# A change to a kernel

A Trainium2 kernel in Tile. Each change is traced through the code before it is run; then its result is given, and at the end why.

## The inputs

From the reference program:

~~~python
D_MODEL = 1024
BATCH = 1
SEQ = 1024
DEPTH = 1
D_MIX = 1024
HG_HEADS = 4
HG_KDIM = 128
HG_VDIM = 128
HG_WIDTH = HG_HEADS * HG_VDIM
HG_CHUNK = 64
SW_HEADS = 4
SW_HDIM = 64
SW_WIDTH = SW_HEADS * SW_HDIM
SW_PATTERNS = ((128, 1), (512, 4), (2048, 16))
SW_BLOCK = 128
RK_HEADS = 4
RK_HDIM = 64
RK_WIDTH = RK_HEADS * RK_HDIM
RK_DECAY_LORA = 64
RK_AAA_LORA = 64
RK_MV_LORA = 32
RK_GATE_LORA = 128
RK_GN_EPS = 64e-5
HG_IN = 4 * HG_WIDTH
SW_IN = 3 * SW_WIDTH
RK_IN = 3 * RK_WIDTH + RK_DECAY_LORA + RK_AAA_LORA + RK_GATE_LORA
N_IN = HG_IN + SW_IN + RK_IN
D_FF = 2816
CONV_W = 3
PLE_DIM = 256
NORM_EPS = 1e-6
kernel_name = 'hymba_style_hgrn2_dilated_rwkv7_hybrid'
~~~

The reference program's inputs, by name, type and shape:

~~~text
x: float32 [1, 1024, 1024]
p: float32 [1, 1, 1024, 256]
w_in: float32 [1, 1024, 3840]
w_out: float32 [1, 1024, 1024]
norm_mix_g: float32 [1, 1024]
norm_ffn_g: float32 [1, 1024]
norm_ple_g: float32 [1, 1024]
final_norm_g: float32 [1024]
hgrn_lower_bounds: float32 [1, 512]
hgrn_gnorm_g: float32 [1, 512]
rwkv_mu: float32 [1, 1024]
rwkv_w0: float32 [1, 256]
rwkv_w2: float32 [1, 64, 256]
rwkv_a0: float32 [1, 256]
rwkv_a2: float32 [1, 64, 256]
rwkv_g2: float32 [1, 128, 256]
rwkv_k_k: float32 [1, 256]
rwkv_k_a: float32 [1, 256]
rwkv_r_k: float32 [1, 4, 64]
rwkv_ln_w: float32 [1, 256]
rwkv_ln_b: float32 [1, 256]
rwkv_v0: float32 [0, 256]
rwkv_v1: float32 [0, 256, 32]
rwkv_v2: float32 [0, 32, 256]
ffn_up: float32 [1, 1024, 5632]
ffn_conv_w: float32 [1, 3, 5632]
ffn_conv_b: float32 [1, 5632]
ffn_down: float32 [1, 2816, 1024]
ple_proj: float32 [1, 256, 1024]
ple_gate: float32 [1, 1024, 1024]
~~~

## The kernel

This version passes the check below. Parts that the changes do not touch are left out, as marked.

~~~python
import math
from contextlib import ExitStack
from itertools import chain
import numpy as np
import concourse.bass as bass
import concourse.tile as tile
from concourse import mybir
F32 = mybir.dt.float32
F32R = mybir.dt.float32r
U8 = mybir.dt.uint8
AF = mybir.ActivationFunctionType
ALU = mybir.AluOpType
AX = mybir.AxisListType
PSUM = bass.MemoryType.PSUM
P = 128
T = 1024
HT = 512
ND = 8
# ... lines 19 to 37 left out
    same = (pp // 64) == (ff // 64)
# ... lines 39 to 55 left out
def interleave(order, streams):
    live = dict(streams)
    while live:
        for s in order:
            if s in live and next(live[s], STOP) is STOP:
                del live[s]
def handover(a, b, steps=14):
# ... lines 63 to 65 left out
    for i, _ in enumerate(b):
# ... lines 67 to 71 left out
class Trunk:
# ... lines 73 to 77 left out
    def nm(self, s):
        self.uid += 1
        return f"{s}_{self.uid}"
    def load_w(self, src):
        nc = self.nc
        raw = self.wpool.tile([P, 1024], F32, tag="wraw", name=self.nm("wraw"), bufs=2)
        nc.sync.dma_start(raw, src)
        return self.split_w(raw)
    WB = 6
    def split2(self, src, eng):
        nc = self.nc
        hi = self.wpool.tile([P, HT], F32R, tag="whi", name=self.nm("whi"), bufs=self.WB)
        self.cast = nc.scalar.copy(hi, src).ins
        lo = self.wpool.tile([P, HT], F32R, tag="wlo", name=self.nm("wlo"), bufs=self.WB)
        eng.tensor_tensor(lo, src, hi.bitcast(F32), ALU.subtract)
        return hi, lo
    def split_w(self, raw):
        parts = []
        for b in (0, 1):
            self.uid += 1
            parts.append(self.split2(raw[:, b * HT:(b + 1) * HT], self.nc.gpsimd if self.uid % 2 else self.nc.vector))
        def w(k):
            hi, lo = parts[k // 4]
            s = slice((k % 4) * P, (k % 4 + 1) * P)
            return hi[:, s], lo[:, s]
        return w
    def mm3(self, ps, w, x, first, last, halves=(0, 1)):
# ... lines 105 to 112 left out
    def dense(self, ps, w, X, ks, halves=(0, 1)):
        ks = list(range(ks)) if isinstance(ks, int) else ks
        for k in ks:
            self.mm3(ps, w(k), X[k], k == ks[0], k == ks[-1], halves)
    def xall(self):
        X = [({}, {}) for _ in range(ND)]
        for h in (1, 0):
            for k in range(ND):
                X[k][0][h] = self.xpool[h].tile([P, HT], F32R, tag=f"xh{k}", name=self.nm("xh"), bufs=1)
                X[k][1][h] = self.xpool[h].tile([P, HT], F32R, tag=f"xl{k}", name=self.nm("xl"), bufs=1)
        return X
    def split_x(self, dst, hf, src, alt=0):
        nc = self.nc
        hi, lo = dst
        nc.scalar.copy(hi[hf], src)
        eng = nc.gpsimd if alt else nc.vector
        eng.tensor_tensor(lo[hf], src, hi[hf].bitcast(F32), ALU.subtract)
    def rstd_bcast(self, acc, scale, eps, mxp):
        nc = self.nc
        ps, pb = mxp if isinstance(mxp, (tuple, list)) else (mxp.tile([P, n], F32, tag="mx", name=self.nm("ps_ss")) for n in (4, HT))
        return self.rstd_spread(self.rstd(ps, (acc,), scale, eps), pb)
    def rstd(self, ps, accs, scale=1.0 / 1024, eps=EPS, wait=False):
        steps = self.rstd_steps(ps, accs, scale, eps)
        return steps if wait else list(steps)[-1]
    def rstd_steps(self, ps, accs, scale, eps):
        nc = self.nc
        for i, acc in enumerate(accs):
# ... lines 140 to 145 left out
            if i == 0:
                r = self.spool.tile([P, n], F32, tag="rst", name=self.nm("rst"), bufs=2)
                nc.vector.tensor_scalar(r, pi, scale, eps, ALU.mult, ALU.add)
            else:
                nc.vector.scalar_tensor_tensor(r, pi, scale, r, ALU.mult, ALU.add)
# ... lines 151 to 153 left out
    def rstd_spread(self, r2, pb):
        nc = self.nc
        for tb in range(r2.shape[1]):
            nc.tensor.matmul(pb[:, tb * P:(tb + 1) * P], r2[:, tb:tb + 1].broadcast_to([P, P]), self.ident,
                             start=True, stop=True, is_transpose=True)
        return pb
    def spread2(self, pb, r, n):
        for tb in range(n):
            for h in (0, 1):
                self.nc.tensor.matmul(pb[64 * h:64 * h + 64, tb * P:(tb + 1) * P],
                                      r[:, 2 * tb + h:2 * tb + h + 1].broadcast_to([P, 64]), self.ident,
                                      start=True, stop=True)
    def sq_acc(self, acc, src, first):
        nc = self.nc
        if first:
            nc.scalar.activation(acc, src, AF.Square)
        else:
            t = self.spool.tile([P, HT], F32, tag="sqt", name=self.nm("sqt"), bufs=2)
            nc.scalar.activation(t, src, AF.Square)
            nc.vector.tensor_tensor(acc, acc, t, ALU.add)
    def norm_apply(self, pb, h, g0, hf, X, pool=None):
        nc = self.nc
        for k in range(ND):
            t = (pool or self.spool).tile([P, HT], F32, tag="sqt", name=self.nm("nrm"), bufs=4 if pool else 2)
            nc.vector.scalar_tensor_tensor(t, h(k), self.par[:, g0 + k:g0 + k + 1], pb, ALU.mult, ALU.mult)
            self.split_x(X[k], hf, t, alt=k % 2)
    def build(self):
        tc, nc = self.tc, self.nc
        with ExitStack() as st:
# ... lines 183 to 194 left out
            with tc.tile_pool(name="keep", bufs=1) as keep:
# ... lines 196 to 204 left out
            self.pxp = emb.enter_context(self.pool("px", side="right"))
# ... lines 206 to 219 left out
    def pool(self, name, **kw):
        return self.tc.tile_pool(name=name, reuse_waits="tile", **{"bufs": 1, **kw})
    def slot(self, s):
        return self.slots.tile([P, T], F32, tag="slot", name=self.nm(s), bufs=self.NSLOT)
    def setup(self):
# ... lines 225 to 228 left out
        self.ident = self.cst[:, CC_ID:CC_ID + P]
        self.bone = self.cst[:, CC_BONE:CC_BONE + P]
        self.msk = self.cst[:, CC_MSK:CC_MSK + P].rearrange("p (m i) -> p m i", i=64)
        self.id64 = self.cst[:, CC_I64:CC_I64 + 64]
# ... lines 233 to 254 left out
    def proj(self, j):
        ps = self.early.pop(j, None)
        if ps is None:
            w = self.load_w(self.a["w_in"][j])
            ps = self.dps.tile([P, T], F32, tag="dp", name=self.nm("dp"))
            self.dense({0: ps[:, :HT], 1: ps[:, HT:]}, w, self.X, ND)
        return ps
    def scale(self, ps, r):
        self.nc.vector.tensor_tensor(ps, ps, r, ALU.mult)
    def phase_mix(self):
        nc, tc = self.nc, self.tc
        self.mix_norm()
        with tc.tile_pool(name="slots", bufs=1) as slots:
            self.slots, self.NSLOT = slots, 8
# ... lines 269 to 272 left out
        with tc.tile_pool(name="hg", bufs=1) as slots, tc.tile_pool(name="sw", bufs=1) as sp:
            self.slots, self.NSLOT = slots, 11
# ... lines 275 to 285 left out
    def mix_norm(self):
        nc = self.nc
        X = self.xall()
        self.X = X
        self.R = self.keep.tile([P, T], F32, name="rstd")
        g = self.par[:, PC_MIX:PC_MIX + ND]
        halves = [slice(hf * HT, (hf + 1) * HT) for hf in (0, 1)]
        self.ps0 = ExitStack()
        ps0 = self.ps0.enter_context(self.pool("ps0", space=PSUM))
        with self.tc.tile_pool(name="st", bufs=1) as sp:
# ... lines 296 to 299 left out
            xT = self.a["xT"].rearrange("(a two) p t -> a p two t", two=2)
            raws = {}
            for hf, sl in enumerate(halves):
# ... lines 303 to 310 left out
            for hf, sl in enumerate(halves):
                acc = sp.tile([P, HT], F32, tag="sacc", name=self.nm("acc"), bufs=2)
                for k in range(ND):
                    x = xs[hf][k // 2][:, k % 2, :]
                    hi, lo = X[k][0][hf], X[k][1][hf]
                    nc.scalar.activation(hi, x, AF.Copy, scale=g[:, k:k + 1])
                    nc.vector.scalar_tensor_tensor(lo, x, g[:, k:k + 1], hi.bitcast(F32), ALU.mult, ALU.subtract)
                    for j in (0, 1):
                        self.mm3({hf: self.early[j][:, sl]}, w[j](k), X[k], k == 0, k == ND - 1, (hf,))
# ... lines 320 to 328 left out
                self.dense({hf: self.early[2][:, sl]}, w[2], X, ND, halves=(hf,))
    def project_rest(self, js):
        nc = self.nc
        w = None
        for i, j in enumerate(js):
# ... lines 334 to 336 left out
            for k in range(ND):
                self.mm3({0: ps[:, :HT], 1: ps[:, HT:]}, w(k), self.X[k], k == 0, k == ND - 1)
# ... lines 339 to 354 left out
    def finish(self, kind, dst, src, r):
        if kind == 2:
            self.nc.vector.tensor_tensor(dst, src, r, ALU.mult)
        else:
            self.scale(src, r)
            self.nc.scalar.activation(dst, src, AF.Sigmoid)
        if kind in (1, 3):
            self.nc.vector.tensor_tensor(dst, dst, src, ALU.mult)
    def project_late(self, js):
        nc = self.nc
        for j in js:
# ... lines 366 to 370 left out
            for hf in (0, 1):
                ps = self.mxp.tile([P, HT], F32, tag="mx", name=self.nm("zp"))
                self.dense({hf: ps}, w, self.X, ND, halves=(hf,))
                dst = slice((hf ^ turn) * HT, ((hf ^ turn) + 1) * HT)
# ... lines 375 to 387 left out
    def mix_in(self, j, ti, name, slot=None):
        nc = self.nc
        ps = self.proj(j)
        self.scale(ps, self.R)
        t = (slot or self.slot)(name)
        nc.scalar.activation(t, ps, AF.Copy, scale=self.omm[:, ti:ti + 1])
        nc.vector.scalar_tensor_tensor(t[:, 1:], ps[:, :T - 1], self.par[:, PC_MU + ti:PC_MU + ti + 1],
                                       t[:, 1:], ALU.mult, ALU.add)
        return t
    def rwkv(self):
        nc, tc = self.nc, self.tc
        lt = self.mix_in(0, 6, "lora")
        nc.scalar.activation(lt[0:64, :], lt[0:64, :], AF.Tanh)
        sg = self.mix_in(1, 7, "sg")
        nc.scalar.activation(sg, sg, AF.Sigmoid)
        self.z = {}
        js = iter((*range(8, 16), 24, 25, 26, 16, 17, 20, 21, 19, 23, 27, 28, 29, 18, 22))
        for p in (0, 1):
            d = {}
            with tc.tile_pool(name=f"pre{p}", bufs=1) as tp:
                self.rwkv_prep(p, tp, lt, d)
                self.rwkv_inverse(p, tp, d)
            lead, n = self.FILL[p]
            fill = self.project_rest([next(js) for _ in range(n)])
            for _ in range(8 * lead):
                next(fill)
            with tc.tile_pool(name=f"rk{p}", bufs=1) as rp:
                self.rwkv_main(p, rp, sg, d, fill)
            self.rwkv_norm(p, sg, d, 1, fill)
            for _ in fill:
                pass
        self.rest = list(js)
    FILL = (5, 10), (4, 8)
    def rwkv_prep(self, p, tp, lt, d):
        nc, par = self.nc, self.par
        def tr(name):
            return tp.tile([P, T], F32, tag="tr", name=self.nm(name), bufs=8)
        def col(c):
            return par[:, c + p:c + p + 1]
        k = self.mix_in(2 + 3 * p, 2 + p, "k", tr)
        if p == 0:
            self.load_masks(tp)
            self.ps0.close()
            self.mxp = self.psm.enter_context(self.pool("mx", bufs=4, space=PSUM))
        mxp = self.mxp
        sq = tr("kksq")
        nc.scalar.activation(sq, k, AF.Square, scale=col(PC_KK))
        pss = mxp.tile([P, 16], F32, tag="mx", name=self.nm("kks"))
        for tb in range(8):
            nc.tensor.matmul(pss[:, 2 * tb:2 * tb + 2], sq[:, tb * P:(tb + 1) * P], self.bone2, start=True, stop=True)
        r1 = self.spool.tile([P, 16], F32, tag="kr1", name=self.nm("kr1"), bufs=1)
        nc.vector.tensor_scalar(r1, pss, 1e-24, None, ALU.max)
        r2 = self.spool.tile([P, 16], F32, tag="kr2", name=self.nm("kr2"), bufs=1)
        nc.gpsimd.tensor_tensor(r2, r1, self.mhalf, ALU.pow)
        w, a = tr("w"), tr("a")
        for hf in (0, 1):
            sl = slice(hf * HT, (hf + 1) * HT)
            ps = mxp.tile([P, HT], F32, tag="mx", name=self.nm("lo"))
            nc.tensor.matmul(ps, par[0:64, PC_LORA + p * P:PC_LORA + (p + 1) * P], lt[0:64, sl], start=True, stop=True)
            nc.scalar.activation(w[:, sl], ps, AF.Sigmoid, bias=col(PC_W0))
            ps = mxp.tile([P, HT], F32, tag="mx", name=self.nm("lo"))
            nc.tensor.matmul(ps, par[64:128, PC_LORA + p * P:PC_LORA + (p + 1) * P], lt[64:128, sl], start=True, stop=True)
            nc.scalar.activation(a[:, sl], ps, AF.Sigmoid, bias=col(PC_A0))
        nc.scalar.activation(w, w, AF.Exp, scale=-EXP_M05)
        dz = tr("dz")
        w3 = w.rearrange("p (c i) -> p c i", i=64)
        dz3 = dz.rearrange("p (c i) -> p c i", i=64)
        nc.gpsimd.memset(dz, 0.0)
        nc.vector.tensor_copy(dz3[:, :, 0:1], w3[:, :, 0:1])
        nc.vector.memset(w3[:, :, 0:1], 0.0)
        gam = tr("gam")
        nc.vector.tensor_tensor_scan(gam, w, dz, 0.0, ALU.mult, ALU.add)
        ig = tr("ig")
        for hf in (0, 1):
            nc.vector.reciprocal(ig[:, hf * HT:(hf + 1) * HT], gam[:, hf * HT:(hf + 1) * HT])
        ai = tr("ai")
        nc.vector.tensor_tensor(ai, a, ig, ALU.mult)
        r = self.mix_in(3 + 3 * p, 0 + p, "r", tr)
        kkn = tr("kkn")
        for hf in (0, 1):
            sl = slice(hf * HT, (hf + 1) * HT)
# ... lines 469 to 489 stand in the diff
        bv = self.slot("bv")
        prod = tr("prod")
        nc.vector.scalar_tensor_tensor(prod, r, col(PC_RK), k, ALU.mult, ALU.mult)
        for hf in (0, 1):
            sl = slice(hf * HT, (hf + 1) * HT)
            pb = mxp.tile([P, HT], F32, tag="mx", name=self.nm("bon"))
            nc.tensor.matmul(pb, self.bone, prod[:, sl], start=True, stop=True)
# ... lines 497 to 502 stand in the diff
        sc = self.slot("sc")
        sc3 = sc.rearrange("p (c i) -> p c i", i=64)
# ... lines 505 to 513 stand in the diff
        nc = self.nc
        zs = self.zpool.tile([P, T], F32, tag=f"scz{p}", name=f"scz{p}")
        nc.sync.dma_start(zs, d["sc"].rearrange("p c i -> p (c i)"))
        At = tp.tile([64, 32, 32], F32, tag="tr", name=self.nm("At"), bufs=8)
        z4 = zs.rearrange("(h b j) (u c i) -> h b c u j i", h=2, b=2, c=2, i=32)
        for h in (0, 1):
            for b in (0, 1):
                o = (2 * h + b) * 16
                (nc.sync, nc.scalar)[b].dma_start(At[o:o + 16], z4[h, b, b])
        Tb = tp.tile([64, 32, 32], F32, tag="tr", name=self.nm("Tb"), bufs=8)
        nc.gpsimd.memset(Tb, 0.0)
        nc.gpsimd.memset(Tb.rearrange("p a b -> p (a b)")[:, 0:1024:33], 1.0)
        tmp = tp.tile([64, 1024], F32, tag="tr", name=self.nm("Tt"), bufs=8)
        for j in range(31):
            n, m = 31 - j, j + 1
            t3 = tmp[:, :n * m].rearrange("p (a b) -> p a b", b=m)
            nc.vector.tensor_tensor(t3, At[:, j, j + 1:].unsqueeze(2).broadcast_to([64, n, m]),
                                    Tb[:, j, 0:m].unsqueeze(1).broadcast_to([64, n, m]), ALU.mult)
            nc.vector.tensor_tensor(Tb[:, j + 1:, 0:m], Tb[:, j + 1:, 0:m], t3, ALU.add)
        Ub = tp.tile([64, 32, 32], F32, tag="tr", name=self.nm("Ub"), bufs=8)
        nc.vector.tensor_copy(Ub, Tb.rearrange("p i c -> p c i"))
        for nm, t, q in (("T", Tb, nc.sync), ("U", Ub, nc.scalar)):
            z = self.zpool.tile([64, T], F32, tag=f"{nm}z{p}", name=f"{nm}z{p}")
            q.dma_start(z, t.rearrange("p i c -> p (i c)"))
            z4 = z.rearrange("(o u) (i c) -> o i u c", o=4, c=32)
            if nm == "T":
                d["T"] = c = self.slots.tile([P, 16, 32], F32, tag="rk_T", name=self.nm("Tc"), bufs=1)
                for o in range(4):
                    q.dma_start(c[32 * o:32 * o + 32], z4[o])
            else:
                d["U"] = c = self.slots.tile([P, 16, 2, 32], F32, tag="rk_U", name=self.nm("Uc"), bufs=1)
                nc.gpsimd.memset(c, 0.0)
                for o in range(4):
                    q.dma_start(c[32 * o:32 * o + 32, :, o % 2, :], z4[o])
    def rwkv_main(self, p, rp, sg, d, fill):
        y = self.slot("y")
        d.update(y=y, y3=y.rearrange("p (c v) -> p c v", v=64), S=None)
        live = [self.rwkv_join(rp, d)]
        for slot in range(22):
            if slot % 4 == 0 and slot < 16:
                live.append(self.rwkv_group(slot // 4, rp, d))
            if slot == 15:
                live.append(self.rwkv_norm_steps(p, sg, d, 0))
            live = [s for s in live if next(s, STOP) is not STOP]
            next(fill, None)
    def rwkv_join(self, rp, d):
        nc, T1, U = self.nc, d["T"], d["U"]
        py = self.mxp.tile([P, 16, 32], F32, tag="mx", name=self.nm("py"))
        for c in range(16):
            for lo, hi in self.HALVES:
                nc.tensor.matmul(py[hi, c, :], d["sc"][lo, c, 32:64], T1[lo, c, :], start=True, stop=True)
        Y = rp.tile([P, 16, 32], F32, name=self.nm("Y"))
        for _, hi in self.HALVES:
            nc.scalar.copy(Y[hi], py[hi])
        yield
        pu = self.mxp.tile([P, 16, 32], F32, tag="mx", name=self.nm("pu"))
        for c in range(16):
            for lo, hi in self.HALVES:
                nc.tensor.matmul(pu[lo, c, :], Y[hi, c, :], U[hi, c, 1, :], start=True, stop=True)
        for lo, _ in self.HALVES:
            nc.scalar.copy(U[lo, :, 1, :], pu[lo])
        d["U64"] = U.rearrange("p c b i -> p c (b i)")
        yield
    HALVES = tuple((slice(a, a + 32), slice(a + 32, a + 64)) for a in (0, 64))
    def rwkv_norm(self, p, sg, d, hf, fill):
        for _ in self.rwkv_norm_steps(p, sg, d, hf):
            for _ in range(6):
                next(fill, None)
    def rwkv_norm_steps(self, p, sg, d, hf):
        nc, mxp, par = self.nc, self.mxp, self.par
        y, y3 = d["y"], d["y3"]
        def col(c):
            return par[:, c + p:c + p + 1]
        sl, cs = slice(hf * HT, (hf + 1) * HT), slice(8 * hf, 8 * hf + 8)
        y, y3 = y[:, sl], y3[:, cs, :]
        if hf == 0:
            d["o"] = self.keep.tile([P, T], F32, tag="oc", name=self.nm("oc"), bufs=2)
        o = d["o"][:, sl]
        mean = self.spool.tile([P, 8], F32, tag="kr1", name=self.nm("gnm"), bufs=1)
        nc.vector.tensor_reduce(mean, y3, AX.X, ALU.add)
        nc.vector.tensor_scalar(mean, mean, 1.0 / 64, None, ALU.mult)
        nc.vector.tensor_tensor(y3, y3, mean.unsqueeze(2).broadcast_to([P, 8, 64]), ALU.subtract)
        nc.scalar.activation(o, y, AF.Square)
        var = self.spool.tile([P, 8], F32, tag="kr2", name=self.nm("gnv"), bufs=1)
        nc.vector.tensor_reduce(var, o.rearrange("p (c v) -> p c v", v=64), AX.X, ALU.add)
        nc.vector.tensor_scalar(var, var, 1.0 / 64, GN_EPS, ALU.mult, ALU.add)
        rs = self.spool.tile([P, 8], F32, tag="kr3", name=self.nm("gnr"), bufs=1)
        nc.gpsimd.tensor_tensor(rs, var, self.mhalf[:, :8], ALU.pow)
        nc.vector.tensor_tensor(y3, y3, rs.unsqueeze(2).broadcast_to([P, 8, 64]), ALU.mult)
# ... lines 603 to 611 stand in the diff
        nc.tensor.matmul(pg, par[:, PC_G2 + p * P:PC_G2 + (p + 1) * P], sg[:, sl], start=True, stop=True)
        nc.vector.tensor_tensor(o, o, pg, ALU.mult)
        if hf:
            self.o[6 + p] = d["o"]
            self.dump(f"o{6 + p}", d["o"])
        yield
    def dump(self, name, t):
        if name in self.dbg:
            self.nc.sync.dma_start(self.dbg[name], t)
    def rwkv_group(self, g, rp, d):
        nc, mxp = self.nc, self.mxp
        cs = slice(4 * g, 4 * g + 4)
        ar, gC = d["ar"], d["gC"]
        def c3(t):
            return t.rearrange("p (c i) -> p c i", i=64)[:, cs, :]
        def rt(name, shape, bufs=2):
            return rp.tile(shape, F32, tag=name, name=self.nm(name), bufs=bufs)
        def mx(name, *shape):
# ... lines 630 to 705 stand in the diff
        nc, par = self.nc, self.par
        sp = self.spool
        lb = par[:, PC_LB:PC_LB + 4]
        e = sp.tile([P, 4], F32, tag="lbe", name="lbe", bufs=1)
        nc.vector.tensor_tensor(e, lb, lb, ALU.subtract)
        nc.scalar.activation(e, e, AF.Exp)
        s = sp.tile([P, 4], F32, tag="lbs", name="lbs", bufs=1)
        nc.vector.reciprocal(s, e)
        nc.vector.tensor_tensor(s, s, e, ALU.mult)
        self.lb = self.cpool.tile([P, 4], F32, name="lb")
        nc.vector.tensor_tensor(self.lb, s, s, ALU.subtract)
        self.olb = self.cpool.tile([P, 4], F32, name="olb")
        nc.vector.tensor_scalar(self.olb, self.lb, -1.0, 1.0, ALU.mult, ALU.add)
    def hgrn_head(self, h):
        nc, mxp, par, spool = self.nc, self.mxp, self.par, self.spool
        j0 = 8 + 4 * h
        def view(t, off, *dims):
            return bass.AP(t.tensor, t.offset + off, [t.ap[0], *dims])
        f = self.zload(j0, self.slot)
        q = self.zload(j0 + 1, self.slot)
        yield
        nc.vector.tensor_scalar(f, f, self.olb[:, h:h + 1], self.lb[:, h:h + 1], ALU.mult, ALU.add)
        k = self.slot("hk")
        for a, b in ((0, HT), (HT, 0)):
            nc.vector.tensor_scalar(k[:, a:a + HT], f[:, b:b + HT], -1.0, 1.0, ALU.mult, ALU.add)
        qt = self.slot("qt")
        nc.vector.tensor_tensor(qt, q, f, ALU.mult)
        yield
        S = self.slot("hS")
        nc.gpsimd.memset(S[:, HT:], 0.0)
        S3 = [S[:, a:a + HT].rearrange("p (c i) -> p c i", i=P) for a in (0, HT)]
        def mask(l):
            return self.hgmask(l).unsqueeze(1).broadcast_to([P, 4, P])
        Tt = self.slot("hT")
        off = 0
        Tc = f
        for i in (0, 1):
            sc = mxp.tile([P, 4, P], F32, tag="mx", name=self.nm("hsc"))
            for c in range(4):
                nc.tensor.matmul(sc[:, c, :], k[:, (1 - i) * HT + c * P:(1 - i) * HT + (c + 1) * P],
                                 q[:, i * HT + c * P:i * HT + (c + 1) * P], start=True, stop=True)
            nc.vector.copy_predicated(S3[i], mask(0), sc)
        def blocks(l):
            n = 1 << (l - 1)
            return n, HT // n, ([HT + n, 2], [2 * n, 256 // n], [1, n])
        def keys(l):
            n, nb, half = blocks(l)
            ks = spool.tile([P, HT], F32, tag="sqt", name=self.nm("ks"), bufs=2)
            nc.scalar.copy(view(ks, 0, [n, 2], [2 * n, nb // 2], [1, n]), view(k, 0, *half))
            return ks
        ks = keys(1)
        yield
        for l in range(1, 8):
            n, nb, half = blocks(l)
            qq = view(qt, 0, *half)
            sc = mxp.tile([P, 4, P], F32, tag="mx", name=self.nm("hsc"))
            for c in range(4):
                nc.tensor.matmul(sc[:, c, :], ks[:, c * P:(c + 1) * P],
                                 view(qt, c * P, [2 * n, 64 // n], [HT + n, 2], [1, n]), start=True, stop=True)
            nc.vector.copy_predicated(S3[0], mask(l), sc)
            (nc.gpsimd if l % 2 else nc.vector).tensor_tensor(
                view(k, 0, *half), view(k, 0, *half), view(Tc, nb + 1, [-nb - 1, 2], [2, nb // 2], [0, n]), ALU.mult)
            nc.vector.tensor_tensor(qq, qq, view(Tc, 1, [nb - 1, 2], [2, nb // 2], [0, n]), ALU.mult)
            if l < 7:
                ks = keys(l + 1)
            Tn = Tt[:, off:off + nb]
            T3 = Tc.rearrange("p (b two) -> p b two", two=2)
            nc.vector.tensor_tensor(Tn, T3[:, :, 0], T3[:, :, 1], ALU.mult)
            Tc = Tn
            off += nb
            if l == 7:
                vc = self.zload(j0 + 2, self.slot)
            yield
        nc.vector.copy_predicated(S3[1], mask(8), S3[0])
        nc.vector.copy_predicated(S3[0], mask(8), self.zero.unsqueeze(1).broadcast_to([P, 4, P]))
        V = self.slot("hV")
        for hf in (0, 1):
            pt = mxp.tile([P, HT], F32, tag="mx", name=self.nm("vt"))
            for c in range(4):
                nc.tensor.transpose(pt[:, c * P:(c + 1) * P], vc[:, hf * HT + c * P:hf * HT + (c + 1) * P], self.ident)
            nc.scalar.copy(V[:, hf * HT:(hf + 1) * HT], pt)
        kt = self.slot("hkt")
        for hf in (0, 1):
            pt = mxp.tile([P, HT], F32, tag="mx", name=self.nm("vt"))
            for c in range(4):
                nc.tensor.transpose(pt[:, c * P:(c + 1) * P], k[:, hf * HT + c * P:hf * HT + (c + 1) * P], self.ident)
            nc.scalar.copy(kt[:, hf * HT:(hf + 1) * HT], pt)
        yield
        st = self.slot("hst")
        def at(cc, swap=False):
            c = (4 + cc if cc < 4 else 7 - cc) ^ (4 if swap else 0)
            return slice(c * P, (c + 1) * P)
        for hf in (0, 1):
            pk = mxp.tile([P, 4, P], F32, tag="mx", name=self.nm("hkv"))
            for c in range(4):
# ... lines 801 to 803 left out
                nc.tensor.matmul(pk[:, c, :], kt[:, at(cc, True)], V[:, at(cc)], start=True, stop=True)
            for c in range(4):
# ... lines 806 to 809 left out
                if cc == 0:
                    nc.vector.tensor_copy(dst, pk[:, c, :])
                else:
                    nc.vector.scalar_tensor_tensor(dst, st[:, cc * P:(cc + 1) * P],
                                                   Tc[:, at(cc).start // P:at(cc).start // P + 1], pk[:, c, :],
# ... lines 815 to 817 left out
        for hf in (0, 1):
            po = mxp.tile([P, 4, P], F32, tag="mx", name=self.nm("hpo"))
            for c in range(4):
                cc = 7 - c if hf == 0 else c
                s = at(cc)
                nc.tensor.matmul(po[:, c, :], S[:, s], V[:, s], start=True, stop=cc == 0)
# ... lines 824 to 831 left out
        nc.vector.tensor_reduce(ss, sq.rearrange("p (c v) -> p c v", v=P), AX.X, ALU.add)
# ... lines 833 to 838 left out
        for hf in (0, 1):
            sl = slice((1 - hf) * HT, (2 - hf) * HT)
            pt = mxp.tile([P, HT], F32, tag="mx", name=self.nm("vt"))
            for c in range(4):
                nc.tensor.transpose(pt[:, c * P:(c + 1) * P], o3[:, hf * 4 + c, :], self.ident)
            nc.vector.scalar_tensor_tensor(oa[:, sl], pt if hf else pt[:, ::-1], par[:, PC_GN + h:PC_GN + h + 1], oa[:, sl], ALU.mult, ALU.mult)
# ... lines 845 to 847 left out
    def swa(self, sp):
        pend, fin, load = [], None, self.swa_load(sp, 0)
        yield
        for p in (0, 1):
            d = load
            self.swa_values_in(d)
            for qb in range(10):
# ... lines 855 to 863 left out
                if qb < 8:
                    pend.append((qb, *cur))
# ... lines 866 to 869 left out
    def swa_load(self, sp, p):
        d = {"p": p}
        for i, n in enumerate("qkv"):
# ... lines 873 to 875 left out
    def swa_values_in(self, d):
        nc, vc = self.nc, d["v"]
        V = self.sp.tile([P, T], F32, tag="sslot", name=self.nm("sV"), bufs=4)
        for hf in (0, 1):
            pt = self.mxp.tile([P, HT], F32, tag="mx", name=self.nm("vt"))
            for c in range(4):
                nc.tensor.transpose(pt[:, c * P:(c + 1) * P], vc[:, hf * HT + c * P:hf * HT + (c + 1) * P], self.ident)
            nc.scalar.copy(V[:, hf * HT:(hf + 1) * HT], pt)
        d["V"] = V.rearrange("p (b c) -> p b c", c=P)
    HEADS = slice(0, 64), slice(64, 128)
    def swa_scores(self, sp, d, qb):
# ... lines 887 to 892 left out
        for b in range(0, nk, HT):
            w = min(HT, nk - b)
            for h, hs in enumerate(self.HEADS):
                nc.tensor.matmul(pq[h][:, b:b + w], d["q"][hs, qb * P:nk], d["k"][hs, b:b + w], start=True, stop=True)
        lgs = []
        for h in (0, 1):
# ... lines 899 to 903 left out
            nc.scalar.activation(lg[:, :nk], lg[:, :nk], AF.Exp, bias=nm, scale=-1.0,
                                 accum_out=den[:, 2 * qi + h:2 * qi + h + 1])
            lgs.append(lg)
        return den, lgs
    def swa_turn(self, sp, qb, den, lgs):
        nc, nk, pT = self.nc, (qb + 1) * P, []
        for lg in lgs:
            t = sp.tile([P, T], F32, tag="pT", name=self.nm("pT"), bufs=2)
            pT.append(t)
            for b in range(0, nk, HT):
                w = min(HT, nk - b)
                pt = self.mxp.tile([P, HT], F32, tag="mx", name=self.nm("swt"))
                for kb in range(w // P):
                    nc.tensor.transpose(pt[:, kb * P:(kb + 1) * P], lg[:, b + kb * P:b + (kb + 1) * P], self.ident)
                (nc.vector.tensor_copy if b else nc.scalar.copy)(t[:, b:b + w], pt[:, :w])
        return qb, den, pT
    def swa_values(self, sp, d, qb, den, pT):
# ... lines 921 to 925 left out
        for kb in range(qb + 1):
            for h, hs in enumerate(self.HEADS):
# ... lines 928 to 932 left out
    def swa_out(self, d, qb, o, den):
# ... lines 934 to 936 left out
        os = slice((qb - 3) * P, (qb + 1) * P)
# ... lines 938 to 942 left out
    def o_split(self, k):
        if self.O is None:
            self.done.append(k)
# ... lines 946 to 948 left out
    def phase_out(self, hp, x0, emb):
# ... lines 950 to 957 left out
        def rows(m, halves):
# ... lines 959 to 962 left out
            if len(turns) > 1:
                ws.append(self.load_w(self.a["w_out"][turns[1][0]]))
# ... lines 965 to 977 left out
        for i, n in enumerate(("p1", "p2")):
# ... lines 979 to 981 left out
        px, pw = [], []
        parts = [(px, self.pxp, "pT", 0), (pw, pwp, "ple_proj", 0), (px, self.pxp, "pT", 1), (pw, pwp, "ple_proj", 1)]
# ... lines 984 to 994 left out
        for m in range(5):
            self.embed(m, pw, px, self.dps.tile([P, T], F32, tag="dp", name=self.nm("dp")))
        self.pe_in = (pw, px)
        return pb
    def embed(self, m, pw, px, ps):
        s = slice(m * P, (m + 1) * P)
        for k in (0, 1):
            (wh, wl), (xh, xl) = pw[k], px[k]
# ... lines 1003 to 1009 left out
    def pe_load(self, raws, dst, pool, src, k):
        raw = raws.tile([P, T], F32, tag="praw", name=self.nm("praw"), bufs=2)
        self.nc.sync.dma_start(raw, self.a[src][k])
        hi, lo = (pool.tile([P, T], F32R, name=self.nm(n)) for n in ("peh", "pel"))
        for c in (slice(0, HT), slice(HT, T)):
            self.nc.scalar.copy(hi[:, c], raw[:, c])
            self.nc.vector.tensor_tensor(lo[:, c], raw[:, c], hi[:, c].bitcast(F32), ALU.subtract)
        dst.append((hi, lo))
    def mul(self, *jobs):
        nc = self.nc
        for k in range(4):
            s = slice(k * P, (k + 1) * P)
            for part in range(3):
                for ps, w, X, start in jobs:
                    nc.tensor.matmul(ps, w[part == 2][:, s], X[k][part == 1], start=start and k == part == 0,
# ... lines 1025 to 1034 left out
    def op_split(self, n, k, src):
        hi, lo = self.TX[n][k]
        self.nc.scalar.copy(hi, src)
        self.nc.vector.tensor_tensor(lo, src, hi.bitcast(F32), ALU.subtract)
# ... lines 1039 to 1047 left out
    def ffn_first(self):
        self.units = [{"f": f} for f in range(NFF)]
        for d in self.units[:2]:
            d["raw"], d["rav"] = self.load_up(d["f"]), self.load_up(NFF + d["f"])
        for d in self.units[:2]:
            d["w1"] = self.split2(d["raw"][:, :HT], self.nc.vector)
    def ffn_operands(self, hs, up, emb):
# ... lines 1055 to 1057 left out
        first = self.units[:2]
# ... lines 1059 to 1097 left out
    def phase_up(self):
# ... lines 1099 to 1120 left out
        def unit(d, prev):
# ... lines 1122 to 1137 left out
            if prev:
                jobs.append((prev["G"][:, HT:], ws["3"], TX["p3"], False))
            if new:
                d["G"] = self.banks("g")
                jobs.append((d["G"][:, :HT], ws["1"], TX["p1"], True))
# ... lines 1143 to 1152 left out
            if prev:
                jobs.append((prev["V"][:, :HT], ws["4"], TX["p4"], False))
# ... lines 1155 to 1162 left out
            if new:
                jobs.append((d["G"][:, :HT], ws["2"], TX["p2"], False))
# ... lines 1165 to 1169 left out
        def conv(d, part):
# ... lines 1171 to 1176 left out
            nc.scalar.activation(t, u, AF.Identity, bias=par[:, PC_CB + j:PC_CB + j + 1], scale=cw[2])
# ... lines 1178 to 1203 left out
        for d in self.units:
# ... lines 1205 to 1214 left out
    def phase_down(self, ple):
# ... lines 1216 to 1225 left out
        S = {k: self.tile16(6 + k, F32) for k in (0, 1)}
# ... lines 1227 to 1229 left out
        for k in range(2, NK):
            S[k] = xl.tile([P, HT], F32, name=f"sr{k}")
        hp.append(ple.enter_context(self.pool("h3")))
# ... lines 1233 to 1239 left out
        def op_p1(k):
            nc.sync.dma_start(S[k], block(k, 1, 1))
            return S[k]
        def op_p7(k):
            nc.sync.dma_start(W1[k], block(k, 2, 1))
            V.tensor_tensor(S[k], S[k], W1[k], ALU.add)
            return S[k]
        def op_p6(k):
            nc.sync.dma_start(W2[k], block(k, 2, 2))
            V.tensor_tensor(S[k], S[k], W2[k], ALU.add)
            return S[k]
# ... lines 1251 to 1255 left out
        def op_p2(k):
            t = wst.tile([P, HT], F32, tag="ws", name=self.nm("ws"), bufs=4)
            nc.sync.dma_start(t, block(k, 1, 2))
            V.tensor_tensor(S[k], S[k], t, ALU.add)
            return t
        def op_p3(k):
            return S[k]
# ... lines 1263 to 1305 left out
        self.X = [({}, {}) for _ in range(ND)]
        xp = {0: ple.enter_context(self.pool("x0", side="right")), 1: ple.enter_context(self.pool("x1"))}
        for hf in (0, 1):
            for k in range(ND):
                for i in (0, 1):
                    self.X[k][i][hf] = xp[hf].tile([P, HT], F32R, name=self.nm("xh"))
# ... lines 1312 to 1314 left out
    def ple_norm(self, hf):
        acc = self.wst.tile([P, HT], F32, tag="ws", name=self.nm("acc"), bufs=4)
        for i, m in enumerate((4, 5, 6, 7, 0, 1, 2, 3)):
# ... lines 1318 to 1322 left out
        self.norm_apply(self.rstd_spread(r, b[:, HT:]), lambda k: self.h[k][hf], PC_PLE, hf, self.X)
    def phase_ple(self, ple):
# ... lines 1325 to 1338 left out
        def quarter(c, accs):
            q = slice(c * Q, (c + 1) * Q)
# ... lines 1341 to 1361 left out
        def gate(m, hf, ps, t, pe, q=slice(0, HT)):
# ... lines 1363 to 1367 left out
        for hf in (0, 1):
            sl = slice(hf * HT, (hf + 1) * HT)
            acc = pp.tile([P, HT], F32, tag="acc", name=self.nm("acc")) if hf == 0 else \
                self.wst.tile([P, HT], F32, tag="ws", name=self.nm("acc"), bufs=4)
            for m in range(ND):
# ... lines 1373 to 1380 left out
                self.dense({hf: ps}, w, self.X, ND, halves=(hf,))
                gate(m, hf, ps, t, pe)
                self.sq_acc(acc, self.h[m][hf], m == 0)
                if hf and m < shared:
                    hm = self.h[m][hf]
                    nc.scalar.activation(hm, hm, AF.Copy, scale=self.par[:, PC_FIN + m:PC_FIN + m + 1])
# ... lines 1387 to 1391 left out
        def part(c, ks):
            q = slice(c * Q, (c + 1) * Q)
            for k in ks:
                self.mm3({1: pair[:, c * HT:c * HT + Q]}, w(k), [{1: x[1][:, q]} for x in self.X[k]], k == 0, k == ND - 1, (1,))
        def rest(c):
            q = slice(c * Q, (c + 1) * Q)
# ... lines 1398 to 1468 left out
~~~

## The check

Each version is built for the chip and then run in the instruction-level simulator with its race detector on. The run must end, and the outputs must be finite and agree with the reference within bounds. A version can fail by a data race, a semaphore race, a deadlock, NaN or inf, wrong values, a read of memory that it has not written, or a refusal by the build. The simulator fills memory that was never written with NaN and refuses most reads of bytes that still belong to an earlier tile. Tile gives a tile its slot at its first write; tiles of one tag take their slots in the order in which the code first writes them, while other ready work may be reordered; a deadlock over slots is found when the kernel is built.

## Change 1, to the kernel above

~~~diff
--- before.py
+++ after.py
@@ -469,21 +469,21 @@
             pb = mxp.tile([P, HT], F32, tag="mx", name=self.nm("kkb"))
             self.spread2(pb, r2[:, 8 * hf:8 * hf + 8], 4)
             nc.vector.scalar_tensor_tensor(kkn[:, sl], k[:, sl], col(PC_KK), pb, ALU.mult, ALU.mult)
-        ar = self.slots.tile([P, 16, 2, 64], F32, tag="rk_ar", name=self.nm("ar"), bufs=1)
+        ar = self.slots.tile([P, 2, 16, 64], F32, tag="rk_ar", name=self.nm("ar"), bufs=1)
         def c3(t):
             return t.rearrange("p (c i) -> p c i", i=64)
         g3, kk3 = c3(gam), c3(kkn)
         be, kh = self.slot("bhat"), self.slot("khat")
         nc.vector.tensor_tensor(be, ai, kkn, ALU.mult)
-        nc.vector.scalar_tensor_tensor(ar[:, :, 0, 1:], kk3[:, :, 1:], -1.0, g3[:, :, :63], ALU.mult, ALU.mult)
-        nc.scalar.activation(ar[:, :, 0, 0:1], kk3[:, :, 0:1], AF.Copy, scale=-1.0)
+        nc.vector.scalar_tensor_tensor(ar[:, 0, :, 1:], kk3[:, :, 1:], -1.0, g3[:, :, :63], ALU.mult, ALU.mult)
+        nc.scalar.activation(ar[:, 0, :, 0:1], kk3[:, :, 0:1], AF.Copy, scale=-1.0)
         d.update(ar=ar, be=be, kh=kh)
         self.rwkv_scores(p, tp, d)
         v = d["v"] = self.mix_in(4 + 3 * p, 4 + p, "v")
         t = tr("ka")
         nc.vector.tensor_scalar(t, a, -1.0, col(PC_KA), ALU.add, ALU.mult)
         nc.vector.scalar_tensor_tensor(k, t, 1.0, k, ALU.add, ALU.mult)
-        nc.vector.tensor_tensor(ar[:, :, 1, :], c3(r), g3, ALU.mult)
+        nc.vector.tensor_tensor(ar[:, 1, :, :], c3(r), g3, ALU.mult)
         nc.gpsimd.tensor_tensor(kh, k, ig, ALU.mult)
         gC = self.spool.tile([P, 16], F32, tag="gC", name=self.nm("gC"), bufs=1)
         nc.vector.tensor_copy(gC.unsqueeze(2), g3[:, :, 63:64])
@@ -497,6 +497,9 @@
             nc.vector.tensor_tensor(bv[:, sl], v[:, sl], pb, ALU.mult)
         d.update(bv=bv, gC=gC)
     QUADS = slice(0, 64), slice(64, 128)
+    CROSS = [(2 * b + c, 2 * b + h, slice(64 * h, 64 * h + 64), slice(64 * c, 64 * c + 64))
+             for b in (0, 1) for h, c in ((0, 0), (1, 1), (0, 1), (1, 0))]
+    SAME = [(e, slice(c, c + 64)) for e in range(4) for c in (0, 64)]
     def rwkv_scores(self, p, tp, d):
         nc, mxp = self.nc, self.mxp
         be3 = d["be"].rearrange("p (c i) -> p c i", i=64)
@@ -505,9 +508,8 @@
         for g in range(4):
             cs = slice(4 * g, 4 * g + 4)
             ps = mxp.tile([P, 4, 64], F32, tag="mx", name=self.nm("sc"))
-            for u in range(4):
-                for q in self.QUADS:
-                    nc.tensor.matmul(ps[q, u, :], be3[q, 4 * g + u, :], d["ar"][q, 4 * g + u, 0, :], start=True, stop=True)
+            for u, e, h, c in self.CROSS:
+                nc.tensor.matmul(ps[c, e, :], be3[h, 4 * g + u, :], d["ar"][h, 0, 4 * g + u, :], start=True, stop=True)
             nc.vector.tensor_tensor(sc3[:, cs, :], ps, self.msk[:, 0, :].unsqueeze(1).broadcast_to([P, 4, 64]), ALU.mult)
         d["sc"] = sc3
     def rwkv_inverse(self, p, tp, d):
@@ -603,9 +605,8 @@
         yield
         yield
         pt = mxp.tile([P, HT], F32, tag="mx", name=self.nm("yt"))
-        for c in range(8):
-            for q in self.QUADS:
-                nc.tensor.matmul(pt[q, c * 64:(c + 1) * 64], y3[q, c, :], self.id64[q], start=True, stop=True)
+        for c in range(4):
+            nc.tensor.transpose(pt[:, c * P:(c + 1) * P], y[:, c * P:(c + 1) * P], self.ident)
         nc.vector.tensor_scalar(o, pt, col(PC_LNW), col(PC_LNB), ALU.mult, ALU.add)
         nc.vector.tensor_tensor(o, o, d["bv"][:, sl], ALU.add)
         pg = mxp.tile([P, HT], F32, tag="mx", name=self.nm("pg"))
@@ -630,76 +631,77 @@
             return mxp.tile([P, *shape], F32, tag="mx", name=self.nm(name))
         def wide(t, *dims):
             return t.unsqueeze(1).broadcast_to([P, 4, *dims])
-        units = [(u, q) for u in range(4) for q in self.QUADS]
-        a, r = ar[:, cs, 0, :], ar[:, cs, 1, :]
+        a, r = ar[:, 0, cs, :], ar[:, 1, cs, :]
         be, kh, v = c3(d["be"]), c3(d["kh"]), c3(d["v"])
         W, KV = rt("W", [P, 2, 4, 128]), rt("KV", [P, 2, 4, 64])
         for srcs, dst in (((a, be), W[:, :, :, 0:64]), ((kh, v), KV)):
             pt = mx("pt", 2, 4, 64)
             for i, src in enumerate(srcs):
-                for u, q in units:
-                    nc.tensor.matmul(pt[q, i, u, :], src[q, u, :], self.id64[q], start=True, stop=True)
+                for b in (0, 2):
+                    nc.tensor.transpose(pt[:, i, b:b + 2, :], src[:, b:b + 2, :], self.ident)
             nc.scalar.copy(dst, pt)
         yield
         AR = rt("AR", [P, 4, 2, 64])
         ps = mx("sk", 4, 2, 64)
-        for u, q in units:
-            nc.tensor.matmul(ps[q, u, :, :], kh[q, u, :], ar[q, 4 * g + u, :, :], start=True, stop=True)
+        for u, e, h, c in self.CROSS:
+            nc.tensor.matmul(ps[c, e, :, :], kh[h, u, :], ar[h, :, 4 * g + u, :], start=True, stop=True)
         nc.vector.tensor_tensor(AR, ps, wide(self.msk, 2, 64), ALU.mult)
         ps = mx("sr", 4, 64)
-        for u, q in units:
-            nc.tensor.matmul(ps[q, u, :], be[q, u, :], r[q, u, :], start=True, stop=True)
+        for u, e, h, c in self.CROSS:
+            nc.tensor.matmul(ps[c, e, :], be[h, u, :], r[h, u, :], start=True, stop=True)
         nc.vector.tensor_tensor(W[:, 1, :, 64:128], ps, wide(self.msk[:, 1, :], 64), ALU.mult)
         yield
         pk = mx("pk", 4, 64)
-        for u, q in units:
-            nc.tensor.matmul(pk[q, u, :], AR[q, u, 0, :], KV[q, 1, u, :], start=True, stop=True)
+        for e, c in self.SAME:
+            nc.tensor.matmul(pk[c, e, :], AR[c, e, 0, :], KV[c, 1, e, :], start=True, stop=True)
         nc.scalar.copy(W[:, 0, :, 64:128], pk)
         yield
         X = rt("X", [P, 4, 128])
         px = mx("px", 4, 128)
-        for u, q in units:
-            nc.tensor.matmul(px[q, u, :], d["U64"][q, 4 * g + u, :], W[q, 0, u, :], start=True, stop=True)
+        for e, c in self.SAME:
+            nc.tensor.matmul(px[c, e, :], d["U64"][c, 4 * g + e, :], W[c, 0, e, :], start=True, stop=True)
         nc.scalar.copy(X, px)
         yield
         MG = rt("MG", [P, 4, 128])
         pg = mx("pgm", 4, 128)
-        for u, q in units:
-            nc.tensor.matmul(pg[q, u, :], X[q, u, 0:64], W[q, 1, u, :], start=True, stop=True)
+        for u, e, h, c in self.CROSS:
+            nc.tensor.matmul(pg[h, u, :], X[c, e, 0:64], W[c, 1, e, :], start=True, stop=True)
         nc.vector.tensor_tensor(MG[:, :, 0:64], pg[:, :, 0:64], wide(self.id64, 64), ALU.add)
         nc.vector.tensor_tensor(MG[:, :, 64:128], pg[:, :, 64:128], r, ALU.add)
         N = rt("N", [P, 4, 64])
         pn = mx("pn", 4, 64)
-        for u in range(4):
-            for q in self.QUADS:
-                nc.tensor.matmul(pn[q, u, :], W[q, 1, u, 0:64], X[q, u, 64:128], start=True, stop=False)
-            for q in self.QUADS:
-                nc.tensor.matmul(pn[q, u, :], KV[q, 0, u, :], KV[q, 1, u, :], start=False, stop=True)
+        for i in range(0, 8, 2):
+            for u, e, h, c in self.CROSS[i:i + 2]:
+                nc.tensor.matmul(pn[h, u, :], W[c, 1, e, 0:64], X[c, e, 64:128], start=True, stop=False)
+            for u, e, h, c in self.CROSS[i:i + 2]:
+                nc.tensor.matmul(pn[h, u, :], KV[c, 0, e, :], KV[c, 1, e, :], start=False, stop=True)
         nc.vector.tensor_tensor(N, pn, gC[:, cs].unsqueeze(2).broadcast_to([P, 4, 64]), ALU.mult)
         yield
         before = []
         for u in range(4):
-            c = 4 * g + u
+            t = 4 * g + u
             S = d["S"]
             before.append(S)
-            if c < 15:
+            if t < 15:
                 d["S"] = rt("S", [P, 64], bufs=7)
                 if S is None:
                     nc.vector.tensor_copy(d["S"], N[:, u, :])
                 else:
                     pS = mx("pS", 64)
-                    for q in self.QUADS:
-                        nc.tensor.matmul(pS[q], MG[q, u, 0:64], S[q], start=True, stop=True)
-                    nc.vector.scalar_tensor_tensor(d["S"], pS, gC[:, c:c + 1], N[:, u, :], ALU.mult, ALU.add)
+                    for h in self.QUADS:
+                        nc.tensor.matmul(pS[h], MG[h, u, 0:64], S[h], start=True, stop=True)
+                    nc.vector.scalar_tensor_tensor(d["S"], pS, gC[:, t:t + 1], N[:, u, :], ALU.mult, ALU.add)
             yield
         py = mx("pyo", 4, 64)
-        for u, S in enumerate(before):
-            terms = [(W[:, 1, u, 64:128], X[:, u, 64:128]), (AR[:, u, 1, :], KV[:, 1, u, :])]
-            if S is not None:
-                terms.append((MG[:, u, 64:128], S))
-            for i, (w, x) in enumerate(terms):
-                for q in self.QUADS:
-                    nc.tensor.matmul(py[q, u, :], w[q], x[q], start=i == 0, stop=i == len(terms) - 1)
+        for i in range(0, 8, 2):
+            two = self.CROSS[i:i + 2]
+            for u, e, h, c in two:
+                nc.tensor.matmul(py[c, e, :], W[c, 1, e, 64:128], X[c, e, 64:128], start=True, stop=False)
+            for u, e, h, c in two:
+                nc.tensor.matmul(py[c, e, :], AR[c, e, 1, :], KV[c, 1, e, :], start=False, stop=before[u] is None)
+            for u, e, h, c in two:
+                if before[u] is not None:
+                    nc.tensor.matmul(py[c, e, :], MG[h, u, 64:128], before[u][h], start=False, stop=True)
         nc.scalar.copy(d["y3"][:, cs, :], py)
         yield
     def hgrn_setup(self):
~~~

### Trace

1. Hunks in order.
- H1: `ar` (tag `rk_ar`, bufs 1) goes from [P,16,2,64] to [P,2,16,64]; its three writers are reindexed.
- H2: new tables `CROSS` (u, e, h, c) and `SAME` (e, c).
- H3: score matmuls write `ps[c, e]` from `be3[h, 4g+u]` and `ar[h, 0, 4g+u]`; tag `mx`.
- H4: in `rwkv_norm_steps`, 16 identity matmuls become 4 transposes of 128×128 into `pt`.
- H5: `rwkv_group`: transposes fill `pt` for `W` and `KV`; `sk`, `sr`, `pgm`, `pn`, `pyo` use `CROSS`; `pk`, `px` use `SAME`; `c` is renamed `t`.

2. `CROSS` by hand. For b=0, (h,c) = (0,0),(1,1),(0,1),(1,0) give (u,e) = (0,0),(1,1),(1,0),(0,1). For b=1: (2,2),(3,3),(3,2),(2,3). Old layout A: partitions = head, slot = chunk u. New layout B: partition half c = chunk parity, slot e = 2b + head. Each of the 8 (c,e) cells and each of the 8 (h,u) cells appears once, so every PSUM tile is fully written.

3. H1. `ar` stays 8 KiB per partition. `ar[:, 0, :, 1:]` and `[:, 0, :, 0:1]` fill half 0 before `rwkv_scores`; `ar[:, 1]` is written before `rwkv_main`. `ar[h, :, 4g+u, :]` is a moving operand [64,2,64] with step 1024 elements, inside the row and below the 16-bit step limit. Output `ps[c, e, :, :]` has 128 columns, which matches.

4. Transposes into `pt`. `src[:, b:b+2, :]` is [128 channels, 2×64 tokens], contiguous for `a` only because of H1, and for `be`, `kh`, `v` through `c3`. The result has partition = parity·64 + token and columns = head·64 + channel, so slot b + head: layout B. `pt` [P,2,4,64] fp32 is 2048 B, one bank; four writes of 128 columns cover it. Input fp32, output fp32, `self.ident` 128×128: legal. How the builder treats a 3-D operand of `transpose` is not printed.

5. Inverse path. `sc` is now in B with global slot 4g+e. `z4` splits partitions as (2,2,32) and columns as (16,2,32); no line there uses the meaning of the partition half or slot. `T`, `U` and `rwkv_join` return to the same (half, slot) cell. `d["U64"][c, 4g+e]` is therefore the B cell that `W[c, 0, e]` needs. `msk` is applied as before per 64-half; its construction is mostly left out, but both halves held token rows in A and hold token rows in B.

6. Algebra, cell (u,e,h,c) = (1,0,head 0,parity 1), group g=2, chunk 9. `sk`: `kh[0:64, 1]`, `ar[0:64, :, 9]` to `ps[64:128, 0]`, B. `pk`, `px`: all operands B at (c,e). `pgm`: `X[64:128, 0, 0:64]`, `W[64:128, 1, 0]` to `pg[0:64, 1]`, A, added to `r` (A) and `id64`. `pn` likewise lands in A, scaled by `gC[:, cs]` (A). `S` stays A. `py[64:128, 0]` sums two B terms and `MG[0:64, 1, 64:128]` against `before[1][0:64]`: head 0, chunk 9, tokens on the output partitions. The indices agree.

7. H4. `y3[:, cs]` holds B. The group norm reduces over 64 values per (token, slot), which is one head. Block c of the half is slots 2c, 2c+1 = head 0, head 1 for a chunk pair; its transpose gives partition = head·64 + v and columns = 128 tokens in order. For hf=1, c=3: slots 14,15, chunks 14,15, tokens 896 to 1023. `o`, `bv`, `sg` match.

8. Written-bits in `pn`. Pair i=0: starts at `pn[0:64, 0]` and `pn[64:128, 1]`, disjoint quadrants; both close before pair i=2, (u,h) = (1,0),(0,1), starts. The Trainium skill, "PSUM — Partial Sum Buffer", states that a start clears bits, not data, over the bank on the written quadrants, so closed groups keep their sums. In `py` each pair has c = 0 and 1, so again disjoint. For g=0, u=0, `before[0] is None` sets `stop` on the second term. Accumulation is sound.

9. Row tiles and banks. The same page states that different row tiles may not write one bank at once, and that two such writes of one tiling mode into one bank × quadrant raise the collision error. The Trainium skill, "TensorE: Matmul & The Clock Gate", states that matmuls start and end in program order but tiles in different row groups overlap, starting a few ns apart. Order therefore does not exclude overlap. The row tile is the operands' start partition, the quadrants are the output's.

10. Before the change, in the loops that it alters, each quadrant of a PSUM tile saw one row tile: rows 0:64 wrote partitions 0:64, rows 64:128 wrote 64:128. `rwkv_join` too: `py[32:64]` only from rows 0:32, `py[96:128]` only from rows 64:96. The passing code shares banks across row tiles but, within one PSUM tile, never a quadrant.

11. H3 after the change, g=0, one bank (`ps` is 1024 B), as (rows → output): 1: 0→0:64; 2: 64→64:128; 3: 0→64:128; 4: 64→0:64; 5: 0→0:64. Matmuls 2 and 3 are adjacent on TensorE, write quadrants 2 and 3 of the same bank, and come from row tiles 64 and 0, at 64 columns each. Matmuls 4 and 5 do the same on quadrants 0 and 1. Is there a wait between them? They write different columns (e=1 and e=0), their inputs are ready together, and Tile gives two TensorE writes queue order only. No printed line adds a wait or a separate tile. This is an unordered same bank × quadrant write from two row tiles, on every g.

12. Remaining places. `sk`, `sr`, `pgm` follow the same sequence and have the same 2/3 and 4/5 pairs. `pn` has it between pairs: the last write of i=0 is rows 64→64:128; i=2 writes rows 64→0:64, then rows 0→64:128. In `py`, pair i=2 cell c=1 accumulates from rows 64:128 twice, then from `MG[0:64]`, rows 0:64, into the same bytes, with one matmul or none between. `pk`, `px`, `pS` keep rows equal to output and are free of it.

13. Slots. The count and order of `mx` and `rt` tiles are unchanged, and the transposes write and read the same tiles as the removed matmuls; no new slot cycle arises.

14. Weighing. Values, coverage, written-bits and space close. The fault left is step 11: writes from different row tiles into one bank × quadrant with nothing between them, first met in `rwkv_scores` for p=0, g=0, and present in program order on every schedule. A refusal of the 3-D transpose operand or the crossed tile position is possible but rests on nothing printed. The forecast is a PSUM bank conflict reported as a data race; a pass remains if the detector accepts queue order there.

Verdict before the run: it fails with a data race (chance of passing: 30 in 100).

### Result

The version failed with a data race.

~~~text
PsumBankConflict: PSUM bank conflict (core 0): PE WRITE(sc_113_595) and the earlier PE WRITE(sc_113_595) both use PSUM bank 5, partitions 64-95, and nothing orders them: the earlier instruction is PE instruction #298 and engine PE is only synchronized with PE instructions through #282. PSUM collision: two Tensor Engine matmuls from different row tiles (stationary operands at SBUF partitions 64 and 0, tiling mode 64x64) write the same PSUM bank quadrant (partitions 64-127 and 64-127) without ordering. The PE array runs different row tiles of one tiling mode concurrently; on trn2 this is NRT error 1004 (PSUM_COLLISION) at 4 or more fp32 columns per matmul and silently wrong sums at 1-2 columns.
Prior Instruction I-597 :  PE Matmult out=[dt.float32@sc_113_595_set+16448:[[256, 64], [1, 64]]] in=[dt.float32@ar_109_588_set+131136:[[2048, 64], [1, 64]], dt.float32@bhat_110_589_set+65600:[[1024, 64], [1, 64]]] start_tensor_calc=True stop_tensor_calc=True tile_size=(64, 64) tile_position=(64, 64) 
Current Instruction I-598 :  PE Matmult out=[dt.float32@sc_113_595_set+16384:[[256, 64], [1, 64]]] in=[dt.float32@ar_109_588_set+64:[[2048, 64], [1, 64]], dt.float32@bhat_110_589_set+64:[[1024, 64], [1, 64]]] start_tensor_calc=True stop_tensor_calc=True tile_size=(64, 64) tile_position=(0, 64) 
~~~

## Trying a fix

Step 11 found this fault. I-597 and I-598 are entries 2 and 3 of `CROSS` in `rwkv_scores`: stationary rows 64, then 0, both into partitions 64-127 of bank 5, with PE synchronized only through #282. Step 12's `sk`, `sr`, `pgm`, `pn` and `pyo` need the same separation by row tile.

~~~diff
--- before.py
+++ after.py
@@ -508,8 +508,10 @@
         for g in range(4):
             cs = slice(4 * g, 4 * g + 4)
-            ps = mxp.tile([P, 4, 64], F32, tag="mx", name=self.nm("sc"))
+            ps = [mxp.tile([P, 2, 64], F32, tag="mx", name=self.nm("sc")) for _ in (0, 1)]
             for u, e, h, c in self.CROSS:
-                nc.tensor.matmul(ps[c, e, :], be3[h, 4 * g + u, :], d["ar"][h, 0, 4 * g + u, :], start=True, stop=True)
-            nc.vector.tensor_tensor(sc3[:, cs, :], ps, self.msk[:, 0, :].unsqueeze(1).broadcast_to([P, 4, 64]), ALU.mult)
+                nc.tensor.matmul(ps[e % 2][c, u // 2, :], be3[h, 4 * g + u, :], d["ar"][h, 0, 4 * g + u, :], start=True, stop=True)
+            for i in (0, 1):
+                nc.vector.tensor_tensor(sc3[:, 4 * g + i:4 * g + 4:2, :], ps[i],
+                                        self.msk[:, 0, :].unsqueeze(1).broadcast_to([P, 2, 64]), ALU.mult)
         d["sc"] = sc3
     def rwkv_inverse(self, p, tp, d):
@@ -631,5 +633,7 @@
             return mxp.tile([P, *shape], F32, tag="mx", name=self.nm(name))
         def wide(t, *dims):
-            return t.unsqueeze(1).broadcast_to([P, 4, *dims])
+            return t.unsqueeze(1).broadcast_to([P, 2, *dims])
+        def pair(name, *shape):
+            return [mx(name, 2, *shape) for _ in (0, 1)]
         a, r = ar[:, 0, cs, :], ar[:, 1, cs, :]
         be, kh, v = c3(d["be"]), c3(d["kh"]), c3(d["v"])
@@ -643,12 +647,14 @@
         yield
         AR = rt("AR", [P, 4, 2, 64])
-        ps = mx("sk", 4, 2, 64)
+        ps = pair("sk", 2, 64)
         for u, e, h, c in self.CROSS:
-            nc.tensor.matmul(ps[c, e, :, :], kh[h, u, :], ar[h, :, 4 * g + u, :], start=True, stop=True)
-        nc.vector.tensor_tensor(AR, ps, wide(self.msk, 2, 64), ALU.mult)
-        ps = mx("sr", 4, 64)
+            nc.tensor.matmul(ps[e % 2][c, u // 2, :, :], kh[h, u, :], ar[h, :, 4 * g + u, :], start=True, stop=True)
+        for i in (0, 1):
+            nc.vector.tensor_tensor(AR[:, i:4:2, :, :], ps[i], wide(self.msk, 2, 64), ALU.mult)
+        ps = pair("sr", 64)
         for u, e, h, c in self.CROSS:
-            nc.tensor.matmul(ps[c, e, :], be[h, u, :], r[h, u, :], start=True, stop=True)
-        nc.vector.tensor_tensor(W[:, 1, :, 64:128], ps, wide(self.msk[:, 1, :], 64), ALU.mult)
+            nc.tensor.matmul(ps[e % 2][c, u // 2, :], be[h, u, :], r[h, u, :], start=True, stop=True)
+        for i in (0, 1):
+            nc.vector.tensor_tensor(W[:, 1, i:4:2, 64:128], ps[i], wide(self.msk[:, 1, :], 64), ALU.mult)
         yield
         pk = mx("pk", 4, 64)
@@ -664,17 +670,20 @@
         yield
         MG = rt("MG", [P, 4, 128])
-        pg = mx("pgm", 4, 128)
+        pg = pair("pgm", 128)
         for u, e, h, c in self.CROSS:
-            nc.tensor.matmul(pg[h, u, :], X[c, e, 0:64], W[c, 1, e, :], start=True, stop=True)
-        nc.vector.tensor_tensor(MG[:, :, 0:64], pg[:, :, 0:64], wide(self.id64, 64), ALU.add)
-        nc.vector.tensor_tensor(MG[:, :, 64:128], pg[:, :, 64:128], r, ALU.add)
+            nc.tensor.matmul(pg[u % 2][h, u // 2, :], X[c, e, 0:64], W[c, 1, e, :], start=True, stop=True)
+        for i in (0, 1):
+            nc.vector.tensor_tensor(MG[:, i:4:2, 0:64], pg[i][:, :, 0:64], wide(self.id64, 64), ALU.add)
+            nc.vector.tensor_tensor(MG[:, i:4:2, 64:128], pg[i][:, :, 64:128], r[:, i:4:2, :], ALU.add)
         N = rt("N", [P, 4, 64])
-        pn = mx("pn", 4, 64)
+        pn = pair("pn", 64)
         for i in range(0, 8, 2):
             for u, e, h, c in self.CROSS[i:i + 2]:
-                nc.tensor.matmul(pn[h, u, :], W[c, 1, e, 0:64], X[c, e, 64:128], start=True, stop=False)
+                nc.tensor.matmul(pn[u % 2][h, u // 2, :], W[c, 1, e, 0:64], X[c, e, 64:128], start=True, stop=False)
             for u, e, h, c in self.CROSS[i:i + 2]:
-                nc.tensor.matmul(pn[h, u, :], KV[c, 0, e, :], KV[c, 1, e, :], start=False, stop=True)
-        nc.vector.tensor_tensor(N, pn, gC[:, cs].unsqueeze(2).broadcast_to([P, 4, 64]), ALU.mult)
+                nc.tensor.matmul(pn[u % 2][h, u // 2, :], KV[c, 0, e, :], KV[c, 1, e, :], start=False, stop=True)
+        for i in (0, 1):
+            nc.vector.tensor_tensor(N[:, i:4:2, :], pn[i],
+                                    gC[:, 4 * g + i:4 * g + 4:2].unsqueeze(2).broadcast_to([P, 2, 64]), ALU.mult)
         yield
         before = []
@@ -694,14 +703,17 @@
             yield
         py = mx("pyo", 4, 64)
-        for i in range(0, 8, 2):
-            two = self.CROSS[i:i + 2]
-            for u, e, h, c in two:
-                nc.tensor.matmul(py[c, e, :], W[c, 1, e, 64:128], X[c, e, 64:128], start=True, stop=False)
-            for u, e, h, c in two:
-                nc.tensor.matmul(py[c, e, :], AR[c, e, 1, :], KV[c, 1, e, :], start=False, stop=before[u] is None)
-            for u, e, h, c in two:
-                if before[u] is not None:
-                    nc.tensor.matmul(py[c, e, :], MG[h, u, 64:128], before[u][h], start=False, stop=True)
+        for e, c in self.SAME:
+            nc.tensor.matmul(py[c, e, :], W[c, 1, e, 64:128], X[c, e, 64:128], start=True, stop=False)
+            nc.tensor.matmul(py[c, e, :], AR[c, e, 1, :], KV[c, 1, e, :], start=False, stop=True)
         nc.scalar.copy(d["y3"][:, cs, :], py)
+        pm = pair("pm", 64)
+        for u, e, h, c in self.CROSS:
+            if before[u] is not None:
+                nc.tensor.matmul(pm[e % 2][c, u // 2, :], MG[h, u, 64:128], before[u][h], start=True, stop=True)
+        for i in (0, 1):
+            for j, c in enumerate(self.QUADS):
+                b = int(before[j] is None)
+                dst = d["y3"][c, 4 * g + 2 * b + i:4 * g + 4:2, :]
+                nc.vector.tensor_tensor(dst, dst, pm[i][c, b:2, :], ALU.add)
         yield
     def hgrn_setup(self):
~~~

Every crossed bank now receives one stationary row tile. The `MG` terms leave `py` for their own pair and join in SBUF. At most three `mx` tiles are live within the final step, against four slots, and none is held over a yield. For `g` = 0 the unwritten `u` = 0 cell is skipped. Strided slices, rounding and a value fault hidden behind the first stop remain risks, yet a pass is likely. Chance of passing: 82 in 100.

The patched version passed the check.

The run confirms that the check accepts the patched version, values included; it was not run on a chip. It cures the fault: each crossed product has one PSUM tile per stationary half, and the layout and transposes of the change stay. Given up are the `MG` term's accumulation in `py`, now four VectorE additions per group, and one more `mx` tile at `sc`, `sk`, `sr`, `pgm` and `pn`, two at `pyo`. No hunk was tested alone.

## Why change 1 failed

The Trainium skill, "PSUM — Partial Sum Buffer", gives the rule: unordered TensorE writes from different row tiles of one tiling mode into one bank × quadrant collide, with error 1004 from 4 fp32 columns up; these write 64. Before the change one slice `q` chose both operands and output, which protected these loops. In `py`, row tiles 0 and 64 still share a bank in separate quadrants; the vendor sentence there speaks per bank. That case on a chip: not run.

The trace in hindsight. Step 11 decided it: the pair it singles out, its matmuls 2 and 3 at g=0, is the one reported.

Step 12 is false for `pgm`: "the same 2/3 and 4/5 pairs". There rows come from `c` and the output from `h`: 0→0:64, 64→64:128, 64→0:64, 0→64:128, 0→0:64, so the first conflicting pairs are 1/3, 2/4 and 3/5. Its "one matmul or none between" for `py` is also off: in pair i=2 the `AR` matmul of the cell c=0 always stands, as the code writes it, between the `AR` and `MG` matmuls of the cell c=1; one matmul between is still no wait.

Settled: the build accepts the 3-D `transpose` operands and crossed tile positions (steps 4, 14), and queue order does not satisfy the detector for the reported pair. The patched version keeps the crossed layout, the reshaped `ar` and the transposes, and its values pass, which bears out steps 2 to 7 together. Of step 8, the start and stop order in `pn` is kept, now over two tiles; that of `py` as the change wrote it was not run to the end. Step 5 rested on the left-out construction of `msk`; "never a quadrant" in step 10 also covers `swa_values`, whose matmul operands are left out, and `swa_scores`, where the lines that make `pq` are left out.

To carry over. When a change alters the operand or output partitions of matmuls that use 64 or fewer rows, list row tile and output quadrants for each matmul into a PSUM tile, and check that no quadrant of the bank is written from two row tiles of one tiling mode without a wait or an explicit drain; disjoint columns do not separate them.
